# A change to a kernel

A Trainium2 kernel in raw Bass. Each change is traced through the code before it is run; then its result is given, and at the end why.

## The inputs

From the reference program:

~~~python
D_MODEL = 1024
BATCH = 1
SEQ = 2048
DEPTH = 1
DEC_BATCH = 8
DEC_SEQ = 16
PAST_LEN = 1024
CHUNK = 64
D_MIX = D_MODEL
D_A = D_MIX // 2
A_GROUPS = 4
A_GROUP_DIM = D_A // A_GROUPS
GMLP_CHUNK = 128
D_B = D_MIX - D_A
B_HEADS = 8
B_HEAD_DIM = D_B // B_HEADS
CONV_WIDTH = 4
LRU_C = 8.0
N_GROUPS = 4
EXPERTS_PER_GROUP = 8
N_EXPERTS = N_GROUPS * EXPERTS_PER_GROUP
TOP_K_INNER = 2
D_EXPERT = D_MODEL // 2
MOE_BLOCK = 128
EPS = 1e-6
kernel_name = "hymba_gmlp_rglru_hier_moe_stream_step"
~~~

The reference program's inputs, by name, type and shape:

~~~text
x_prompt: float32 [1, 2048, 1024]
x_sample: float32 [8, 16, 1024]
state_conv: float32 [1, 8, 3, 512]
state_rglru: float32 [1, 8, 512]
norm1_g: float32 [1, 1024]
w_in: float32 [1, 1024, 2048]
gmlp_ln_g: float32 [1, 512]
gmlp_ln_b: float32 [1, 512]
gmlp_w_s: float32 [1, 4, 128, 128]
gmlp_b_s: float32 [1, 4, 128]
conv_w: float32 [1, 4, 512]
conv_b: float32 [1, 512]
lru_w_a: float32 [1, 8, 64, 64]
lru_b_a: float32 [1, 8, 64]
lru_w_x: float32 [1, 8, 64, 64]
lru_b_x: float32 [1, 8, 64]
lru_lambda: float32 [1, 512]
w_out: float32 [1, 1024, 1024]
norm2_g: float32 [1, 1024]
router_group_w: float32 [1, 1024, 4]
router_group_b: float32 [1, 4]
router_expert_w: float32 [1, 1024, 32]
router_expert_b: float32 [1, 32]
expert_w_gate: float32 [1, 32, 1024, 512]
expert_w_up: float32 [1, 32, 1024, 512]
expert_w_down: float32 [1, 32, 512, 1024]
final_norm_g: float32 [1024]
~~~

## The kernel

This version passes the check below. Parts that the changes do not touch are left out, as marked.

~~~python
from contextlib import ExitStack
import concourse.bass as bass
from concourse import mybir
ALU = mybir.AluOpType
ACT = mybir.ActivationFunctionType
AX = mybir.AxisListType
F32 = mybir.dt.float32
U32 = mybir.dt.uint32
I32 = mybir.dt.int32
BF16 = mybir.dt.bfloat16
P = 128
D = 1024
KD = D // P
DA = 512
NC = DA // P
GT = 2
G = GT * P
SEQ = 2048
NPG = SEQ // G
STREAMS, FRAMES = 8, 16
NTOK = SEQ + STREAMS * FRAMES
NTILE = NTOK // P
TAPS = 4
NG, EPG = 4, 8
NE = NG * EPG
DE = 512
KE = DE // P
SIZES = (180, 156, 140, 132, 128)
CH = SIZES[0]
R1 = CH - P
RT = 64
CPE = -(-NTOK // CH)
SLOTS = CPE * CH
TMIN = 66
NW = NE + 1
EPS = 1e-6
GELU_C = 0.7978845608028654
BANKS = 8
BANK = 512
N_PAD = 96
RG = 4
LH = P // 2
# ... lines 43 to 49 stand in the diff
            per = [0] * BANKS
            fresh = 0
            for job in jobs:
                job, _, same = job.partition("@")
                b = self.where[name, same][0] if same else fresh % BANKS
# ... lines 55 to 61 stand in the diff
    def before(self, seg, it, job):
        b, u = self.where[seg, job]
        return it * self.per[seg][b] + (self.first[seg][b] + u)
def group_jobs(tiles, prev, ahead, plain=False):
# ... lines 66 to 76 left out
PAIRS = range(KD // 2)
JOBS = PsumJobs([
    ("start", 1, ["gb0", "gb1"] + [f"xT{j}" for j in range(4)]),
    ("first", 1, group_jobs(GT, 0, GT, True)),
    ("loop", NPG - 2, group_jobs(GT, GT, GT)),
# ... lines 82 to 91 stand in the diff
            return t
        return (g - 1) * 2 * GT + GT + t
# ... lines 94 to 96 left out
def hymba_step(nc, a):
    with ExitStack() as ctx:
        def sb(name, shape, dt=F32):
            return ctx.enter_context(nc.sbuf_tensor(name, shape, dt))
        def sem(name):
            return ctx.enter_context(nc.semaphore(name))
        acc = nc.dram_tensor("acc_rows", [NTOK, DW], F32).ap()
        mixed = nc.dram_tensor("w_mixed", [3, P, 4 * BANK], F32).ap()
        h2_rows = nc.dram_tensor("h2_rows", [NTOK, D], F32).ap()
        table = nc.dram_tensor("slot_table", [NE * SLOTS + CH, 2], U32).ap()
        w_in = sb("w_in_sb", [P, KD * 2048])
        w_out = sb("w_out_sb", [P, KD * D])
# ... lines 109 to 140 left out
        ident = sb("ident", [P, P])
        before = sb("before", [P, P], BF16)
        each = sb("each", [P, P], BF16)
        ones = sb("ones", [P, len(SIZES) * NW])
# ... lines 145 to 173 left out
        count = sb("count", [P, NW])
# ... lines 175 to 189 left out
        pairs = sb("pairs", [P, len(SIZES) + 1])
        diag = vn[:, 1, 0:2 * P].rearrange("p (i n) -> p i n", i=2)
        plan = sb("plan", [1, 2 * P + len(SIZES) + 1], I32)
        idx_in = sb("idx_in", [P, 2, 2], U32)
        idx_out = sb("idx_out", [P, 2, 2], U32)
        idx_nx = sb("idx_nx", [P, 2, 2], U32)
# ... lines 196 to 201 left out
        wg_e = [x.rearrange("p (k f) -> p k f", k=KD) for x in (w_in[:, 0:o], w_in[:, 3 * o:4 * o])]
        wu_e = [x.rearrange("p (k f) -> p k f", k=KD)
                for x in (w_in[:, o:2 * o], rows_m[:].rearrange("p a t d -> p (a t d)"))]
        wd_e = [x.rearrange("p (f d) -> p f d", f=KE)
                for x in (w_in[:, 2 * o:3 * o], cols_m[:].rearrange("p a k n -> p (a k n)"))]
        xg = ri[:].rearrange("p a b c -> p (a b c)").rearrange("p (h d) -> p h d", h=2)
        gate_f = gate_m[:].rearrange("p i a b -> p (i a b)")
# ... lines 209 to 216 stand in the diff
        o += KE * CH
# ... lines 218 to 223 stand in the diff
        tinit = aT.rearrange("p a b -> p (a b)")[:, 0:2 * CH].bitcast(U32).rearrange("p (n t) -> p n t", t=2)
        ps = [ctx.enter_context(nc.psum_tensor(f"ps{b}", [P, BANK], F32)) for b in range(BANKS)]
# ... lines 226 to 261 left out
        q_ready = sem("q_ready")
# ... lines 263 to 269 left out
        h2_stored = [sem(f"h2_stored{t}") for t in range(GT)]
# ... lines 271 to 274 left out
        scattered = sem("scattered")
# ... lines 276 to 282 left out
        diag_ready = sem("diag_ready")
        plan_ready = sem("plan_ready")
        w_loaded = [[sem(f"w_loaded{i}{x}") for x in ("gu", "d")] for i in range(2)]
        ix_loaded = sem("ix_loaded")
# ... lines 287 to 293 stand in the diff
        tok_link = sem("tok_link")
        tok_ready = sem("tok_ready")
        ia_ready = sem("ia_ready")
        oy_ready = sem("oy_ready")
        part_loaded = sem("part_loaded")
        part_stored = sem("part_stored")
        added = sem("added")
        iy_ready = sem("iy_ready")
        ysq_ready = sem("ysq_ready")
        yms_ready = sem("yms_ready")
        yrs_ready = sem("yrs_ready")
        yfin_ready = sem("yfin_ready")
# ... lines 306 to 311 stand in the diff
        def wait_full(eng, seg, it, job):
            eng.wait_ge(psum_full[JOBS.bank(seg, job)], JOBS.before(seg, it, job) + 1)
            return ps[JOBS.bank(seg, job)]
        def wait_free(eng, seg, it, job):
            wait(eng, psum_read[JOBS.bank(seg, job)], JOBS.before(seg, it, job))
            return ps[JOBS.bank(seg, job)]
        def wait_out(eng, seg, it, job):
            eng.wait_ge(psum_read[JOBS.bank(seg, job)], JOBS.before(seg, it, job) + 1)
        def full(seg, job):
            return psum_full[JOBS.bank(seg, job)]
        def read(seg, job):
            return psum_read[JOBS.bank(seg, job)]
        pads = iter(range(N_PAD))
        def carry(eng):
            n = next(pads)
# ... lines 327 to 333 stand in the diff
        block = ctx.enter_context(nc.Block())
        @block.sync
        def _(sp):
# ... lines 337 to 346 left out
            early = [
# ... lines 348 to 476 left out
            def gate_up(e, i):
                for dst, src in ((wg_e[i], a["w_gate"]), (wu_e[i], a["w_up"])):
                    sp.dma_start(dst, src.rearrange("e (k p) f -> e p k f", p=P)[bass.ds(e, 1)]
                                 .rearrange("a p k f -> p (a k) f")).then_inc(w_loaded[i][0], 16)
            def down(e, i):
                sp.dma_start(wd_e[i], a["w_down"].rearrange("e (f p) d -> e p f d", p=P)[bass.ds(e, 1)]
                             .rearrange("a p f d -> p (a f) d")).then_inc(w_loaded[i][1], 16)
            gate_up(0, 0)
            down(0, 0)
            group("last", 0, NPG, 0, 1)
            sp.wait_ge(xn_ready, GT * NPG + 1)
# ... lines 488 to 501 stand in the diff
                    gate_up(e, i)
                    wait_full(sp, "chunk", q + i - 2, "rs")
                    down(e, i)
            sp.wait_ge(state_out, 16 * (NC + 4))
            for t in range(GT):
                n = NPG + (t == 0)
                sp.wait_ge(acc_stored[t], 16 * n)
                sp.wait_ge(h2_stored[t], 16 * n)
        @block.gpsimd
        def _(pool):
            def made(ins, s=const_pool):
                ins.then_inc(s, 1)
            pool.nop().then_inc(pay_free, 1)
# ... lines 515 to 560 left out
            def scatter(n, t):
                pool.wait_ge(slot_ready, n + 1)
                carry(pool)
                for k in range(2):
                    pool.indirect_dma_start(table, bass.IndirectOffsetOnAxis(ap=slot[:, t, k:k + 1], axis=0),
                                            pay[:, t, k, :], None).then_inc(scattered, 16)
            def mix():
                wait_full(pool, "first", 0, "o11")
                nc.gpsimd.tensor_tensor(w_flat[3], w_flat[2], w_flat[3], ALU.subtract).then_inc(mix_ready, 1)
                nc.gpsimd.tensor_tensor(w_flat[2], w_flat[0], w_flat[2], ALU.subtract).then_inc(mix_ready, 1)
                pool.wait_ge(mix_ready, 1)
# ... lines 572 to 577 stand in the diff
                    carry(pool)
# ... lines 579 to 581 left out
                for t in range(ahead):
# ... lines 583 to 588 stand in the diff
                    pool.wait_ge(scattered, 16 * 2 * GT * g)
                    pool.nop().then_inc(pay_free, 1)
# ... lines 591 to 598 left out
            pool.wait_ge(scattered, 16 * 2 * NTILE)
# ... lines 600 to 636 stand in the diff
                                            bass.IndirectOffsetOnAxis(ap=idx_out[0:n, h, 0:1], axis=0),
                                            bounds_check=NTOK - 1, oob_is_err=False).then_inc(part_loaded, 16)
            def roots(n):
                pool.wait_ge(ysq_ready, 2 * n + 3)
# ... lines 641 to 651 stand in the diff
                                            yfin[h], None,
                                            bounds_check=NTOK - 1, oob_is_err=False).then_inc(y_stored, 16)
            def row_numbers(n):
# ... lines 655 to 666 stand in the diff
                    pool.indirect_dma_start(acc, bass.IndirectOffsetOnAxis(ap=idx_a[0:r, h, 0:1], axis=0),
                                            ysb[0:r, h, :], None,
                                            bounds_check=NTOK - 1, oob_is_err=False).then_inc(part_stored, 16)
                if more:
# ... lines 671 to 693 stand in the diff
            carried(7 * chunks + 2)
            roots(chunks)
# ... lines 696 to 703 stand in the diff
                n = tiles * P
                pe.wait_ge(xn_ready, have)
                for j in range(4):
                    bank = wait_free(pe, seg, it, f"xT{j}")
                    for kk in range(2):
                        for t in range(tiles):
                            mm = pe.transpose(bank[:, kk * n + t * P:kk * n + (t + 1) * P],
                                              xa[:, t, (2 * j + kk) * P:(2 * j + kk + 1) * P], ident[:])
                    mm.then_inc(full(seg, f"xT{j}"), 1)
            def group(seg, it, g, tiles, prev, ahead):
                n = tiles * P
                def channels(kind, lo, p):
                    bank = wait_free(pe, seg, it, f"{kind}{p}")
                    for cc in range(2):
                        col = lo + (2 * p + cc) * P
                        for k in range(KD):
                            mm = pe.matmul(bank[:, cc * n:(cc + 1) * n], w_in_v[:, k, col:col + P], hT[:, k, 0:n],
# ... lines 721 to 859 left out
            def count_places(seg, it, tiles, gp):
                bank = wait_free(pe, seg, it, "pf")
                n = tiles * NE
                pe.wait_ge(hot_ready, gp * GT + tiles)
                pe.matmul(bank[:, 0:n], before[:], picked[:, 0:tiles, :], start=True, stop=True)
                mm = pe.matmul(bank[:, n:2 * n], each[:], picked[:, 0:tiles, :], start=True, stop=True)
                mm.then_inc(full(seg, "pf"), 1)
# ... lines 867 to 872 left out
            for h in range(2):
                bank = wait_free(pe, "start", 0, f"gb{h}")
                pe.matmul(bank[:, :], ones[0:1, 0:P], g1row[:, h * BANK:(h + 1) * BANK], start=True, stop=True)\
                    .then_inc(full("start", f"gb{h}"), 1)
# ... lines 877 to 879 left out
            wait_out(pe, "start", 0, "xT3")
# ... lines 881 to 883 left out
            with pe.Fori(1, NPG - 1) as g:
                group("loop", g - 1, g, GT, GT, GT)
            group("final", 0, NPG - 1, GT, GT, 1)
# ... lines 887 to 898 stand in the diff
                    bank = wait_free(pe, seg, q, f"xT{j}")
                    for k in range(2):
                        for h, n in enumerate((P, TMIN) if size > P else (P,)):
                            at = k * (BANK // 2) + h * P
# ... lines 903 to 922 stand in the diff
                def token_rows(job, lo, n):
                    bank = wait_free(pe, "chunk", q, job)
                    for f in range(KE):
                        mm = pe.matmul(bank[:, 0:n], hTm[:, f, 0:P], wd_e[i][:, f, lo:lo + n],
                                       start=(f == 0), stop=(f == KE - 1))
                    mm.then_inc(full("chunk", job), 1)
                token_rows("m0", 0, BANK)
                if size == P:
                    token_rows("m1", BANK, BANK // 2)
# ... lines 932 to 948 stand in the diff
        def _(act):
            def h2_columns(seg, it, t, gp, sq_n):
                if seg != "tail":
                    act.wait_ge(sq_ready, sq_n)
                for i, half in enumerate("ab"):
                    bank = wait_full(act, seg, it, f"h2T{t}{half}")
                    nc.scalar.copy(h2T[:, 4 * i:4 * i + 4, :], bank[:, :].rearrange("p (k n) -> p k n", k=4))\
                        .then_inc(read(seg, f"h2T{t}{half}"), 1)
            def halves(seg, it, t):
                bank = wait_full(act, seg, it, f"lp{t}")
                nc.scalar.copy(lgT[:], bank[:, 0:P]).then_inc(read(seg, f"lp{t}"), 1)
            def router_exp(t, gp):
                act.wait_ge(dv_ready, gp * GT + t + 1)
                nc.scalar.activation(dv[:, t, 0:NG + 1], dv[:, t, 0:NG + 1], ACT.Exp).then_inc(dve_exp, 1)
# ... lines 963 to 1039 left out
            nc.scalar.activation(lamt[:, 2], lamt[:, 1], ACT.Ln, bias=ones[:, 0:1]).then_inc(act_link, 1)
# ... lines 1041 to 1045 left out
            act.wait_ge(sq_ready, squares(NPG, "x1", 0))
            h2_columns("tail", 0, 0, NPG, 0)
# ... lines 1048 to 1054 stand in the diff
                    nc.scalar.copy(xTm[:, 2 * j:2 * j + 2, 0:size], bank[:, :].rearrange("p (x n) -> p x n", x=2)[:, :, 0:size])\
                        .then_inc(read(seg, f"xT{j}"), 1)
            def row_squares(n):
# ... lines 1058 to 1064 stand in the diff
                for f in range(KE):
                    if f == KE - 1:
                        row_squares(q)
# ... lines 1068 to 1085 stand in the diff
        def _(dve):
            V = nc.vector
            def linked(s):
# ... lines 1089 to 1091 left out
                def link(ins):
                    state[1] += 1
                    ins.then_inc(s, 1)
# ... lines 1095 to 1099 left out
            start_p, plink, plan_n = linked(dve_plan)
# ... lines 1101 to 1273 left out
                    V.tensor_copy(both, ps[JOBS.bank(seg, "p1")][:, :]).then_inc(read(seg, "p1"), 1)
# ... lines 1275 to 1337 left out
            def assign(seg, it, tiles, gp):
                bank = places
                wait_out(dve, seg, it, "pf")
                for t in range(tiles):
# ... lines 1342 to 1359 left out
                    ins = V.tensor_tensor(count[:, 0:NE], count[:, 0:NE], bank[:, NE * (tiles + t):NE * (tiles + t + 1)], ALU.add)
                    ins.then_inc(count_ready, 1)
                    dve.wait_ge(count_ready, gp * GT + t + 1)
                    assert assign_n[1] == ASSIGN, assign_n[1]
            group("first", 0, 0, GT, 0, GT)
            dve.wait_ge(const_pool, 9)
            with dve.Fori(1, NPG - 1) as g:
# ... lines 1367 to 1375 stand in the diff
            plink(V.tensor_scalar(whole[:], whole[:], 1.5 * 2 ** 23, None, ALU.add))
            plink(V.tensor_scalar(whole[:], whole[:], -1.5 * 2 ** 23, None, ALU.add))
            plink(V.scalar_tensor_tensor(out=rest[:], in0=whole[:], scalar=-float(CH), in1=count[:],
                                         op0=ALU.mult, op1=ALU.add))
# ... lines 1380 to 1385 stand in the diff
            plink(V.tensor_tensor(nch[:, 0, 0:1], over[:, last, 0:1], whole[:, 0:1], ALU.add))
            plink(V.tensor_scalar(nch[:, 0, 0:1], nch[:, 0, 0:1], 1.0, None, ALU.max))
            plink(V.reduce_sum(pq[:, 4:4 + last], nch[:, 1:, 0:NE], AX.X))
# ... lines 1389 to 1392 left out
            for k in range(1, len(SIZES)):
                V.scalar_tensor_tensor(out=cslot[:, k], in0=whole[:], scalar=float(CH), in1=ebase[:],
                                       op0=ALU.mult, op1=ALU.add)
# ... lines 1396 to 1401 stand in the diff
            V.tensor_scalar(flat(cslot), flat(cslot), pq[:, 2:3], None, ALU.add)
            plink(V.tensor_tensor(flat(mine[:, 0]), flat(mine[:, 0]), flat(mine[:, 1]), ALU.subtract))
            plink(V.tensor_tensor_reduce(flat(mine[:, 1]), flat(mine[:, 0]), flat(cslot), 1.0, 0.0, ALU.mult, ALU.add,
                                         pq[:, 1:2]))
            for k in range(len(SIZES)):
                ins = V.tensor_tensor(mine[:, 1, k], mine[:, 0, k], iota32[:], ALU.mult)
            plink(ins)
            plink(V.reduce_sum(pq[:, 0:1], flat(mine[:, 1]), AX.X))
            plink(V.tensor_scalar(pq[:, 0:1], pq[:, 0:1], float(NE - 1), None, ALU.min))
# ... lines 1411 to 1434 stand in the diff
                                       op0=ALU.mult, op1=ALU.add).then_inc(oy_ready, 1)
                wait(dve, read("chunk", "m0"), JOBS.before("chunk", n, "xT0"))
                wait(dve, read("chunk", "m1"), JOBS.before("chunk", n, "xT1"))
                wait(dve, read("chunk", "rs"), JOBS.before("chunk", n, "xT2"))
                for h, r in enumerate(half_rows):
# ... lines 1440 to 1479 stand in the diff
def kernel(**inputs):
    import numpy as np
# ... lines 1482 to 1510 left out
    rows = lambda v: np.moveaxis(v, (1, 0), (-2, -1)).reshape(*v.shape[2:], DA)
# ... lines 1512 to 1515 left out
~~~

## The check

Each version is built for the chip and then run in the instruction-level simulator with its race detector on. The run must end, and the outputs must be finite and agree with the reference within bounds. A version can fail by a data race, a semaphore race, a deadlock, NaN or inf, wrong values, a read of memory that it has not written, or a refusal by the build. The simulator fills memory that was never written with NaN and refuses most reads of bytes that still belong to an earlier tile.

## Change 1, to the kernel above

~~~diff
--- before.py
+++ after.py
@@ -43,7 +43,7 @@
 DW = D + 16
 FAR = 65536
 class PsumJobs:
-    def __init__(self, segments):
+    def __init__(self, segments, begins):
         self.first, self.per, self.where = {}, {}, {}
         done = [0] * BANKS
         for name, times, jobs in segments:
@@ -55,7 +55,7 @@
                 fresh += not same
                 self.where[name, job] = (b, per[b])
                 per[b] += 1
-            self.first[name], self.per[name] = list(done), per
+            self.first[name], self.per[name] = [d - begins.get(name, 0) * p for d, p in zip(done, per)], per
             done = [d + times * p for d, p in zip(done, per)]
     def bank(self, seg, job):
         return self.where[seg, job][0]
@@ -82,10 +82,10 @@
     ("final", 1, group_jobs(GT, GT, 1)),
     ("last", 1, group_jobs(1, GT, 0, True)),
     ("tail", 1, ["h2T0a", "h2T0b", "lg0", "pf"]),
-    ("plan", 1, ["plan"]),
-    ("pre", 1, [f"xT{j}" for j in PAIRS]),
+    ("early", 1, [f"gu{f}" for f in range(KE)] + [f"p{j}" for j in PAIRS] + ["m0@p0", "m1@p1", "plan@p2", "l0@p3",
+     "l1@gu0", "lgu@gu1", "lh@gu2", "rs@gu3"] + [f"xT{j}@p{j}" for j in PAIRS]),
     ("chunk", 1, [f"gu{f}" for f in range(KE)] + [f"xT{j}" for j in PAIRS] + ["m0@xT0", "m1@xT1", "rs@xT2"]),
-])
+], {"chunk": 1})
 def squares(g, what, t):
     if what == "in":
         if isinstance(g, int) and g == 0:
@@ -209,8 +209,8 @@
         part = gate_f[:, 0:2 * DW].rearrange("p (h d) -> p h d", h=2)
         yfin = [gate_f[:, 2 * DW:2 * DW + D], xcT[0:R1].rearrange("p a b -> p (a b)")]
         o = 0
-        xTm = w_out[:, o:o + KD * CH].rearrange("p (k n) -> p k n", k=KD)
-        o += KD * CH
+        xTm = w_out[:, o:o + KD * (P + RT)].rearrange("p (k n) -> p k n", k=KD)
+        o += KD * (P + RT)
         hTm = w_out[:, o:o + KE * (P + RT)].rearrange("p (k n) -> p k n", k=KE)
         o += KE * (P + RT)
         sg = w_out[:, o:o + KE * CH].rearrange("p (k n) -> p k n", k=KE)
@@ -218,6 +218,9 @@
         ysb = w_out[:, o:o + 2 * DW].rearrange("p (h d) -> p h d", h=2)
         o += 2 * DW
         junk = w_out[:, o:o + D]
+        o += D
+        hrow = w_out[:, o:o + DE]
+        sgl = sg.rearrange("p k n -> p (k n)")[RT:, 0:DE]
         half_rows = (P, R1)
         g1row = vn[0:1].rearrange("p t d -> p (t d)")
         none_yet = aT.rearrange("p a b -> p (a b)")[:, 2 * CH:2 * CH + NTILE * (DW - D)]
@@ -287,7 +290,6 @@
         xg_loaded = sem("xg_loaded")
         sg_ready = sem("sg_ready")
         nx_loaded = sem("nx_loaded")
-        none_loaded = sem("none_loaded")
         io_ready = sem("io_ready")
         zeroed = sem("zeroed")
         marks_ready = sem("marks_ready")
@@ -306,6 +308,8 @@
         y_stored = sem("y_stored")
         moe_carry = sem("moe_carry")
         fg_loaded = sem("fg_loaded")
+        floor_ready = sem("floor_ready")
+        sgl_ready = sem("sgl_ready")
         def wait(eng, s, value):
             if not (isinstance(value, int) and value <= 0):
                 eng.wait_ge(s, value)
@@ -327,7 +331,7 @@
             return eng.tensor_tensor(pad[:, n:n + 1], mhalf[:, 0:1], mhalf[:, 0:1], ALU.mult)
         N_CONST = 12
         def size_ends(eng):
-            return [0] + [eng.value_load(plan[0:1, 2 * P + k:2 * P + k + 1], min_val=2 * k + 2, max_val=P - 2)
+            return [0] + [eng.value_load(plan[0:1, 2 * P + k:2 * P + k + 1], min_val=2 * k + 4, max_val=P - 2)
                           for k in range(len(SIZES))]
         def rest_width(size):
             return RT // 2 if size - P <= RT // 2 else RT
@@ -488,14 +492,24 @@
             sp.dma_start(g1b[:], a["final_g"].broadcast_to([P, D])).then_inc(fg_loaded, 16)
             sp.wait_ge(acc_stored[0], 16 * (NPG + 1))
             sp.wait_ge(h2_stored[0], 16 * (NPG + 1))
-            wait_out(sp, "plan", 0, "plan")
-            chunks = sp.value_load(plan[0:1, 2 * P + len(SIZES) - 1:2 * P + len(SIZES)], min_val=2 * len(SIZES), max_val=P - 2)
+            wait_out(sp, "early", 0, "plan")
+            chunks = sp.value_load(plan[0:1, 2 * P + len(SIZES) - 1:2 * P + len(SIZES)], min_val=2 * len(SIZES) + 2, max_val=P - 2)
             def expert(q):
                 return sp.value_load(plan[0:1, bass.ds(q, 1)], min_val=0, max_val=NE - 1)
             e = expert(1)
             gate_up(e, 1)
             down(e, 1)
-            with sp.Fori(2, chunks, 2) as q:
+            e = expert(2)
+            wait_full(sp, "early", 0, "lgu")
+            gate_up(e, 0)
+            wait_full(sp, "early", 0, "rs")
+            down(e, 0)
+            e = expert(3)
+            wait_full(sp, "chunk", 1, f"gu{KE - 1}")
+            gate_up(e, 1)
+            wait_full(sp, "chunk", 1, "rs")
+            down(e, 1)
+            with sp.Fori(4, chunks, 2) as q:
                 for i in range(2):
                     e = expert(q + i)
                     wait_full(sp, "chunk", q + i - 2, f"gu{KE - 1}")
@@ -572,6 +586,19 @@
                 nc.gpsimd.tensor_tensor(w_flat[0], w_flat[0], w_flat[3], ALU.subtract).then_inc(mix_ready, 1)
                 pool.wait_ge(mix_ready, 3)
                 nc.gpsimd.tensor_tensor(w_flat[1], w_flat[1], w_flat[0], ALU.subtract).then_inc(mix_ready, 1)
+            def gather(h, tokens=NTOK):
+                n = half_rows[h]
+                pool.indirect_dma_start(xg[0:n, h, :], None, h2_rows[0:tokens],
+                                        bass.IndirectOffsetOnAxis(ap=idx_in[0:n, h, 0:1], axis=0),
+                                        bounds_check=tokens - 1, oob_is_err=False).then_inc(xg_loaded, 16)
+            def early_rows():
+                pool.wait_ge(scattered, 16 * 2 * GT * NPG)
+                pool.dma_start(idx_in[:, 0, :], table[0:P]).then_inc(ix_loaded, 16)
+                for t in range(GT):
+                    pool.wait_ge(h2_stored[t], 16 * NPG)
+                pool.wait_ge(q_ready, NPG + 1)
+                pool.wait_ge(ix_loaded, 16)
+                gather(0, SEQ)
             def group(g, tiles, prev, ahead):
                 for t in range(tiles):
                     pool.wait_ge(var_ready, g * GT + t + 1)
@@ -583,6 +610,8 @@
                     root(t, squares(g + 1, "in", t))
                 for t in range(prev):
                     scatter((g - 1) * GT + t, t)
+                if ahead == 0:
+                    early_rows()
                 for t in range(tiles):
                     root(GT + t, squares(g, "x1", t))
                 if prev:
@@ -600,37 +629,35 @@
             def load_index_at(row, dst, s):
                 pool.dma_start(dst[:, 0, :], table[bass.ds(row, P)]).then_inc(s, 16)
                 pool.dma_start(dst[0:R1, 1, :], table[P:][bass.ds(row, R1)]).then_inc(s, 16)
-            def gather():
-                for h, n in enumerate(half_rows):
-                    pool.indirect_dma_start(xg[0:n, h, :], None, h2_rows,
-                                            bass.IndirectOffsetOnAxis(ap=idx_in[0:n, h, 0:1], axis=0),
-                                            bounds_check=NTOK - 1, oob_is_err=False).then_inc(xg_loaded, 16)
-            load_index_at(0, idx_in, ix_loaded)
+            pool.dma_start(idx_in[0:R1, 1, :], table[P:CH]).then_inc(ix_loaded, 16)
             load_index_at(0, idx_nx, nx_loaded)
             for t in range(GT):
                 pool.wait_ge(h2_stored[t], 16 * (NPG + (t == 0)))
                 pool.wait_ge(acc_stored[t], 16 * (NPG + (t == 0)))
             wait_full(pool, "last", 0, "o01")
             pool.wait_ge(ix_loaded, 32)
-            gather()
-            wait_out(pool, "plan", 0, "plan")
-            chunks = pool.value_load(plan[0:1, 2 * P + len(SIZES) - 1:2 * P + len(SIZES)], min_val=2 * len(SIZES), max_val=P - 2)
-            final_q = pool.value_load(plan[0:1, 2 * P + len(SIZES):2 * P + len(SIZES) + 1], min_val=2 * len(SIZES) - 1, max_val=P - 3)
+            gather(1)
+            wait_out(pool, "early", 0, "plan")
+            chunks = pool.value_load(plan[0:1, 2 * P + len(SIZES) - 1:2 * P + len(SIZES)], min_val=2 * len(SIZES) + 2, max_val=P - 2)
+            final_q = pool.value_load(plan[0:1, 2 * P + len(SIZES):2 * P + len(SIZES) + 1], min_val=2 * len(SIZES) + 1, max_val=P - 3)
             def load_index(q, dst, s):
                 row = pool.value_load(plan[0:1, bass.ds(q + P, 1)], min_val=0, max_val=NE * SLOTS)
                 load_index_at(row, dst, s)
             def carried(n):
                 pool.wait_ge(moe_carry, n)
                 carry(pool).then_inc(moe_carry, 1)
+            def gather_rows():
+                for h in range(2):
+                    gather(h)
             pool.wait_ge(xg_loaded, 32)
             load_index(1, idx_in, ix_loaded)
             pool.wait_ge(ix_loaded, 64)
-            wait_full(pool, "pre", 0, "xT3")
-            gather()
+            wait_full(pool, "early", 0, "p3")
+            wait_full(pool, "early", 0, "l1")
+            gather_rows()
             load_index_at(0, idx_y, y_stored)
-            load_index_at(NE * SLOTS, idx_out, none_loaded)
             pool.nop().then_inc(yrs_ready, 1)
-            pool.nop().then_inc(moe_carry, 1)
+            pool.nop().then_inc(moe_carry, 5)
             def fetch_rows():
                 for h, n in enumerate(half_rows):
                     pool.indirect_dma_start(part[0:n, h, :], None, acc,
@@ -641,11 +668,11 @@
                 carried(7 * n + 3)
                 nc.gpsimd.tensor_scalar(rstd[:, 0:2], ssq[:, 0:2], 1.0 / D, EPS, ALU.mult,
                                         ALU.add).then_inc(yms_ready, 1)
-                pool.wait_ge(yms_ready, n + 1)
+                pool.wait_ge(yms_ready, n)
                 nc.gpsimd.tensor_tensor(rstd[:, 0:2], rstd[:, 0:2], mhalf[:, 0:2], ALU.pow).then_inc(yrs_ready, 1)
             def store_rows(n, c):
-                pool.wait_ge(iy_ready, n + 1)
-                pool.wait_ge(yfin_ready, 2 * n + 2)
+                pool.wait_ge(iy_ready, n)
+                pool.wait_ge(yfin_ready, 2 * n)
                 carried(c)
                 for h, r in enumerate(half_rows):
                     pool.indirect_dma_start(a["y"], bass.IndirectOffsetOnAxis(ap=idx_y[0:r, h, 0:1], axis=0),
@@ -655,12 +682,22 @@
                 nc.gpsimd.tensor_copy(tok2[:, :, 0:1], idx_out[:, :, 0:1]).then_inc(tok_link, 1)
                 pool.wait_ge(tok_link, n + 1)
                 nc.gpsimd.tensor_tensor(tok2[:, :, 1:2], tok2[:, :, 0:1], far[:], ALU.add).then_inc(tok_ready, 1)
-            pool.wait_ge(marks_ready, 3)
-            pool.wait_ge(none_loaded, 32)
-            fetch_rows()
-            row_numbers(0)
+            def next_rows(q, c):
+                pool.wait_ge(nx_loaded, 32 * q + 32)
+                carried(c)
+                nc.gpsimd.tensor_copy(idx_out[:], idx_nx[:]).then_inc(io_ready, 1)
+                pool.wait_ge(io_ready, q + 1)
+                carried(c + 1)
+                fetch_rows()
+                row_numbers(q)
+            def more_rows(q, seg, c):
+                pool.wait_ge(ix_loaded, 32 * q + 96)
+                wait_full(pool, seg, q, "xT3")
+                carried(c)
+                gather_rows()
+                load_index(q + 1, idx_nx, nx_loaded)
             def finish(q, more):
-                pool.wait_ge(ia_ready, q + 1)
+                pool.wait_ge(ia_ready, q)
                 for h, r in enumerate(half_rows):
                     pool.wait_ge(added, 2 * q + 1 + h)
                     carried(7 * q + 1 + h)
@@ -671,23 +708,19 @@
                     pool.wait_ge(xg_loaded, 32 * q + 64)
                     load_index(q + 2, idx_in, ix_loaded)
                 roots(q)
-                pool.wait_ge(nx_loaded, 32 * q + 32)
-                pool.wait_ge(part_stored, 32 * q + 32)
-                carried(7 * q + 4)
-                nc.gpsimd.tensor_copy(idx_out[:], idx_nx[:]).then_inc(io_ready, 1)
-                pool.wait_ge(io_ready, q + 1)
-                carried(7 * q + 5)
-                fetch_rows()
-                row_numbers(q + 1)
+                pool.wait_ge(part_stored, 32 * q)
+                next_rows(q, 7 * q + 4)
                 if more:
-                    pool.wait_ge(ix_loaded, 32 * q + 96)
-                    wait_full(pool, "chunk", q, "xT3")
-                carried(7 * q + 6)
-                if more:
-                    gather()
-                    load_index(q + 1, idx_nx, nx_loaded)
+                    more_rows(q, "chunk", 7 * q + 6)
+                else:
+                    carried(7 * q + 6)
                 store_rows(q, 7 * q + 7)
-            with pool.Fori(0, final_q) as q:
+            pool.wait_ge(marks_ready, 3)
+            pool.wait_ge(xg_loaded, 64)
+            load_index(2, idx_in, ix_loaded)
+            next_rows(0, 5)
+            more_rows(0, "early", 7)
+            with pool.Fori(1, final_q) as q:
                 finish(q, True)
             finish(final_q, False)
             carried(7 * chunks + 1)
@@ -696,8 +729,8 @@
             store_rows(chunks, 7 * chunks + 4)
             pool.wait_ge(xg_loaded, 32 * chunks + 32)
             pool.wait_ge(nx_loaded, 32 * chunks)
-            pool.wait_ge(part_stored, 32 * chunks)
-            pool.wait_ge(y_stored, 32 * chunks + 64)
+            pool.wait_ge(part_stored, 32 * final_q)
+            pool.wait_ge(y_stored, 32 * chunks + 32)
         @block.tensor
         def _(pe):
             def inputs(seg, it, tiles, have):
@@ -887,12 +920,6 @@
             group("last", 0, NPG, 1, GT, 0)
             turn("tail", 0, 0, NPG)
             logits("tail", 0, 0)
-            count_places("tail", 0, 1, NPG)
-            bank = wait_free(pe, "plan", 0, "plan")
-            pe.wait_ge(diag_ready, 1)
-            for i in range(2):
-                mm = pe.matmul(bank[:, i * P:(i + 1) * P], ones[:, 0:P], diag[:, i, :], start=True, stop=True)
-            mm.then_inc(full("plan", "plan"), 1)
             def columns(seg, q, n, size):
                 pe.wait_ge(xg_loaded, 32 * n + 32)
                 for j in PAIRS:
@@ -903,20 +930,82 @@
                             mm = pe.transpose(bank[:, at:at + n], xg[0:n, h, (2 * j + k) * P:(2 * j + k + 1) * P],
                                               ident[0:n, 0:n])
                     mm.then_inc(full(seg, f"xT{j}"), 1)
-            columns("pre", 0, 0, CH)
-            wait_out(pe, "plan", 0, "plan")
+            def gate_up(seg, q, i, f, size):
+                bank = wait_free(pe, seg, q, f"gu{f}")
+                for m, w in enumerate((wg_e[i], wu_e[i])):
+                    for k in range(KD):
+                        mm = pe.matmul(bank[:, m * CH:m * CH + size], w[:, k, f * P:(f + 1) * P],
+                                       xTm[:, k, 0:size],
+                                       start=(k == 0), stop=(k == KD - 1))
+                mm.then_inc(full(seg, f"gu{f}"), 1)
+            def rest_rows(seg, q, i, size):
+                bank = wait_free(pe, seg, q, "rs")
+                w = rest_width(size)
+                n = D * w // P
+                for f in range(KE):
+                    for x in range(P // w):
+                        mm = pe.matmul(bank[x * w:(x + 1) * w, 0:n], hTm[:, f, P:P + w], wd_e[i][:, f, x * n:(x + 1) * n],
+                                       start=(f == 0), stop=(f == KE - 1))
+                mm.then_inc(full(seg, "rs"), 1)
+            def early_chunk():
+                pe.wait_ge(xg_loaded, 16)
+                for j in PAIRS:
+                    bank = wait_free(pe, "early", 0, f"p{j}")
+                    for k in range(2):
+                        mm = pe.transpose(bank[:, k * P:(k + 1) * P], xg[:, 0, (2 * j + k) * P:(2 * j + k + 1) * P], ident[:])
+                    mm.then_inc(full("early", f"p{j}"), 1)
+                pe.wait_ge(w_loaded[0][0], 32)
+                wait_out(pe, "early", 0, "p3")
+                gate_up("early", 0, 0, 0, P)
+                count_places("tail", 0, 1, NPG)
+                for f in range(1, KE):
+                    gate_up("early", 0, 0, f, P)
+                wait_out(pe, "early", 0, f"gu{KE - 1}")
+                pe.wait_ge(w_loaded[0][1], 16)
+                for x in range(2):
+                    rows = wait_free(pe, "early", 0, f"m{x}")
+                    for f in range(KE):
+                        if x == 0 and f == 2:
+                            bank = wait_free(pe, "early", 0, "plan")
+                            pe.wait_ge(diag_ready, 1)
+                            for i in range(2):
+                                mm = pe.matmul(bank[:, i * P:(i + 1) * P], ones[:, 0:P], diag[:, i, :], start=True, stop=True)
+                            mm.then_inc(full("early", "plan"), 1)
+                        mm = pe.matmul(rows[:, :], hTm[:, f, 0:P], wd_e[0][:, f, x * BANK:(x + 1) * BANK],
+                                       start=(f == 0), stop=(f == KE - 1))
+                    mm.then_inc(full("early", f"m{x}"), 1)
+                pe.wait_ge(xg_loaded, 32)
+                for j in range(2):
+                    bank = wait_free(pe, "early", 0, f"l{j}")
+                    for k in range(4):
+                        kk = 4 * j + k
+                        mm = pe.transpose(bank[:, k * TMIN:(k + 1) * TMIN], xg[0:TMIN, 1, kk * P:(kk + 1) * P],
+                                          ident[0:TMIN, 0:TMIN])
+                    mm.then_inc(full("early", f"l{j}"), 1)
+                bank = wait_free(pe, "early", 0, "lgu")
+                wait_out(pe, "early", 0, "l0")
+                wait_out(pe, "early", 0, "l1")
+                for k in range(KD):
+                    for m, w in enumerate((wg_e[0], wu_e[0])):
+                        mm = pe.matmul(bank[m * RT:(m + 1) * RT, :], xTm[:, k, P:P + RT], w[:, k, :],
+                                       start=(k == 0), stop=(k == KD - 1))
+                mm.then_inc(full("early", "lgu"), 1)
+                columns("early", 0, 1, CH)
+                bank = wait_free(pe, "early", 0, "lh")
+                wait_out(pe, "early", 0, "lgu")
+                for f in range(KE):
+                    mm = pe.transpose(bank[:, f * TMIN:(f + 1) * TMIN], hrow[0:TMIN, f * P:(f + 1) * P], ident[0:TMIN, 0:TMIN])
+                mm.then_inc(full("early", "lh"), 1)
+                wait_out(pe, "early", 0, "lh")
+                rest_rows("early", 0, 0, CH)
+                wait_out(pe, "early", 0, "xT3")
+            early_chunk()
+            wait_out(pe, "early", 0, "plan")
             ends = size_ends(pe)
-            wait_out(pe, "pre", 0, "xT3")
             def chunk(q, i, size):
                 pe.wait_ge(w_loaded[i][0], 16 * (q - i) + 32)
                 for f in range(KE):
-                    bank = wait_free(pe, "chunk", q, f"gu{f}")
-                    for m, w in enumerate((wg_e[i], wu_e[i])):
-                        for k in range(KD):
-                            mm = pe.matmul(bank[:, m * CH:m * CH + size], w[:, k, f * P:(f + 1) * P],
-                                           xTm[:, k, 0:size],
-                                           start=(k == 0), stop=(k == KD - 1))
-                    mm.then_inc(full("chunk", f"gu{f}"), 1)
+                    gate_up("chunk", q, i, f, size)
                 columns("chunk", q, q + 1, size)
                 wait_out(pe, "chunk", q, f"gu{KE - 1}")
                 pe.wait_ge(w_loaded[i][1], 8 * (q - i) + 16)
@@ -932,17 +1021,11 @@
                     token_rows("rs", BANK + BANK // 2, BANK // 2)
                 else:
                     token_rows("m1", BANK, BANK)
-                    bank = wait_free(pe, "chunk", q, "rs")
-                    w = rest_width(size)
-                    n = D * w // P
-                    for f in range(KE):
-                        for x in range(P // w):
-                            mm = pe.matmul(bank[x * w:(x + 1) * w, 0:n], hTm[:, f, P:P + w], wd_e[i][:, f, x * n:(x + 1) * n],
-                                           start=(f == 0), stop=(f == KE - 1))
-                    mm.then_inc(full("chunk", "rs"), 1)
+                    rest_rows("chunk", q, i, size)
                 wait_out(pe, "chunk", q, "xT3")
+            chunk(1, 1, CH)
             for k, size in enumerate(SIZES):
-                with pe.Fori(ends[k], ends[k + 1], 2) as q:
+                with pe.Fori(ends[k] if k else 2, ends[k + 1], 2) as q:
                     for i in range(2):
                         chunk(q + i, i, size)
         @block.scalar
@@ -1048,7 +1131,6 @@
             wait_out(act, "last", 0, "o01")
             wait_full(act, "last", 0, "u1")
             square(xr[:, 0], GT, squares(NPG, "x1", 0), hT.rearrange("p k n -> p (k n)")[:, 0:D])
-            router_exp(0, NPG)
             def x_columns(seg, q, size):
                 for j in PAIRS:
                     bank = wait_full(act, seg, q, f"xT{j}")
@@ -1058,7 +1140,7 @@
                 for h, r in enumerate(half_rows):
                     act.wait_ge(added, 2 * n + 1 + h)
                     act.wait_ge(ysq_ready, 2 * n + 1 + h)
-                    act.wait_ge(yrs_ready, n + 1)
+                    act.wait_ge(yrs_ready, n)
                     nc.scalar.activation(junk[0:r], ysb[0:r, h, 0:D], ACT.Square, accum_out=ssq[0:r, h:h + 1])\
                         .then_inc(ysq_ready, 1)
             def chunk(q, size):
@@ -1068,18 +1150,39 @@
                     bank = wait_full(act, "chunk", q, f"gu{f}")
                     nc.scalar.activation(sg[:, f, 0:size], bank[:, 0:size], ACT.Silu).then_inc(sg_ready, 1)
                 x_columns("chunk", q, size)
-                act.wait_ge(part_stored, 32 * q + 32)
-                act.wait_ge(yfin_ready, 2 * q + 2)
+                act.wait_ge(part_stored, 32 * q)
+                act.wait_ge(yfin_ready, 2 * q)
                 for x in range(2):
-                    bank = wait_full(act, "chunk", q, f"m{x}")
-                    n = BANK // 2 if x and size == P else BANK
-                    nc.scalar.copy(ysb[:, 0, x * BANK:x * BANK + n], bank[:, 0:n]).then_inc(read("chunk", f"m{x}"), 1)
-            act.nop().then_inc(ysq_ready, 1)
-            x_columns("pre", 0, CH)
-            wait_out(act, "plan", 0, "plan")
+                    token_rows("chunk", q, x, BANK // 2 if x and size == P else BANK)
+            def token_rows(seg, q, x, n):
+                bank = wait_full(act, seg, q, f"m{x}")
+                nc.scalar.copy(ysb[:, 0, x * BANK:x * BANK + n], bank[:, 0:n]).then_inc(read(seg, f"m{x}"), 1)
+            def early_chunk():
+                for j in PAIRS:
+                    bank = wait_full(act, "early", 0, f"p{j}")
+                    nc.scalar.copy(xTm[:, 2 * j:2 * j + 2, 0:P], bank[:, 0:2 * P].rearrange("p (x n) -> p x n", x=2))\
+                        .then_inc(read("early", f"p{j}"), 1)
+                router_exp(0, NPG)
+                for f in range(KE):
+                    bank = wait_full(act, "early", 0, f"gu{f}")
+                    nc.scalar.activation(sg[:, f, 0:P], bank[:, 0:P], ACT.Silu).then_inc(sg_ready, 1)
+                for j in range(2):
+                    bank = wait_full(act, "early", 0, f"l{j}")
+                    nc.scalar.copy(xTm[:, 4 * j:4 * j + 4, P:CH],
+                                   bank[:, 0:4 * TMIN].rearrange("p (x n) -> p x n", x=4)[:, :, 0:R1])\
+                        .then_inc(read("early", f"l{j}"), 1)
+                for x in range(2):
+                    token_rows("early", 0, x, BANK)
+                bank = wait_full(act, "early", 0, "lgu")
+                wait_out(act, "early", 0, f"gu{KE - 1}")
+                nc.scalar.activation(sgl, bank[0:RT, :], ACT.Silu).then_inc(sgl_ready, 1)
+                x_columns("early", 0, CH)
+            act.nop().then_inc(ysq_ready, 3)
+            early_chunk()
+            wait_out(act, "early", 0, "plan")
             ends = size_ends(act)
             for k, size in enumerate(SIZES):
-                with act.Fori(ends[k], ends[k + 1]) as q:
+                with act.Fori(ends[k] if k else 1, ends[k + 1]) as q:
                     chunk(q, size)
             row_squares(ends[-1])
         @block.vector
@@ -1367,9 +1470,17 @@
                 group("loop", g - 1, g, GT, GT, GT)
             group("final", 0, NPG - 1, GT, GT, 1)
             group("last", 0, NPG, 1, GT, 0)
+            V.tensor_scalar(count[:, 0:1], count[:, 0:1], float(P), None, ALU.max).then_inc(floor_ready, 1)
             choose("tail", 0, 0, NPG)
             take_places("tail", 0, 1)
+            dve.wait_ge(floor_ready, 1)
             assign("tail", 0, 1, NPG)
+            def gated(seg, q, f, size):
+                bank = ps[JOBS.bank(seg, f"gu{f}")]
+                dve.wait_ge(sg_ready, KE * q + f + 1)
+                V.tensor_tensor(hTm[:, f, 0:size], bank[:, CH:CH + size], sg[:, f, 0:size], ALU.mult)\
+                    .then_inc(read(seg, f"gu{f}"), 1)
+            gated("early", 0, 0, P)
             start_p(0)
             last = len(SIZES) - 1
             plink(V.tensor_scalar(whole[:], count[:], -(CH - 1) / 2, 1.0 / CH, ALU.add, ALU.mult))
@@ -1380,6 +1491,7 @@
             for k, size in enumerate(SIZES[1:] + (0,)):
                 ins = V.tensor_scalar(over[:, k], rest[:], float(size), None, ALU.is_gt)
             plink(ins)
+            gated("early", 0, 1, P)
             V.tensor_tensor(nch[:, 0], over[:, 0], whole[:], ALU.add)
             plink(V.tensor_tensor(nch[:, 1:], over[:, 1:], over[:, 0:len(SIZES) - 1], ALU.subtract))
             V.memset(nch[:, 1:, 0:1], 0.0)
@@ -1396,6 +1508,7 @@
             plink(V.tensor_tensor(flat(cstart), flat(cend[:]), flat(nch[:]), ALU.subtract))
             plink(V.scalar_tensor_tensor(out=flat(cslot), in0=flat(cstart), scalar=-float(CH), in1=flat(cslot),
                                          op0=ALU.mult, op1=ALU.add))
+            gated("early", 0, 2, P)
             V.tensor_scalar(flat(mine[:, 0]), flat(cstart), pcol[:, 0:1], None, ALU.is_le)
             V.tensor_scalar(pq[:, 2:3], pcol[:], float(CH), None, ALU.mult)
             plink(V.tensor_scalar(flat(mine[:, 1]), flat(cend[:]), pcol[:, 0:1], None, ALU.is_le))
@@ -1411,24 +1524,26 @@
             plink(V.tensor_scalar(pairs[:, 0:len(SIZES)], cend[:, :, NE], 0.5, 0.25, ALU.mult, ALU.add))
             plink(V.tensor_scalar(pairs[:, 0:last + 1], pairs[:, 0:last + 1], 1.5 * 2 ** 23, None, ALU.add))
             plink(V.tensor_scalar(pairs[:, 0:last + 1], pairs[:, 0:last + 1], -1.5 * 2 ** 23, 2.0, ALU.add, ALU.mult))
+            plink(V.tensor_scalar(pairs[:, 0:1], pairs[:, 0:1], 4.0, None, ALU.max))
             for k in range(1, len(SIZES)):
                 plink(V.scalar_tensor_tensor(out=pairs[:, k:k + 1], in0=pairs[:, k - 1:k], scalar=2.0,
                                              in1=pairs[:, k:k + 1], op0=ALU.add, op1=ALU.max))
             V.tensor_scalar(pairs[:, last + 1:], pairs[:, last:last + 1], -1.0, None, ALU.add)
+            gated("early", 0, 3, P)
             plink(V.reduce_sum(pq[:, 3:4], flat(mine[:, 0]), AX.X))
             plink(V.tensor_scalar(pq[:, 3:4], pq[:, 3:4], -float(NE * SLOTS), float(NE * SLOTS), ALU.mult, ALU.add))
             plink(V.tensor_tensor(pq[:, 1:2], pq[:, 1:2], pq[:, 3:4], ALU.add))
             V.tensor_scalar(diag[:, 0], ident[:], pq[:, 0:1], None, ALU.mult)
             V.tensor_scalar(diag[:, 1], ident[:], pq[:, 1:2], None, ALU.mult).then_inc(diag_ready, 1)
-            bank = wait_full(dve, "plan", 0, "plan")
+            bank = wait_full(dve, "early", 0, "plan")
             V.tensor_copy(plan[0:1, 2 * P:2 * P + len(SIZES) + 1], pairs[0:1]).then_inc(plan_ready, 1)
             dve.wait_ge(plan_ready, 1)
-            V.tensor_copy(plan[0:1, 0:2 * P], bank[0:1, 0:2 * P]).then_inc(read("plan", "plan"), 1)
-            wait_out(dve, "plan", 0, "plan")
+            V.tensor_copy(plan[0:1, 0:2 * P], bank[0:1, 0:2 * P]).then_inc(read("early", "plan"), 1)
+            wait_out(dve, "early", 0, "plan")
             ends = size_ends(dve)
             def add_rows(n):
-                dve.wait_ge(part_loaded, 32 * n + 32)
-                dve.wait_ge(tok_ready, n + 1)
+                dve.wait_ge(part_loaded, 32 * n)
+                dve.wait_ge(tok_ready, n)
                 V.scalar_tensor_tensor(out=idx_a[:], in0=part[:, :, D:D + 1], scalar=float(FAR), in1=tok2[:, :, 0:1],
                                        op0=ALU.mult, op1=ALU.add).then_inc(ia_ready, 1)
                 V.scalar_tensor_tensor(out=offy[:], in0=part[:, :, D:D + 1], scalar=-float(FAR), in1=tok2[:, :, 1:2],
@@ -1440,40 +1555,51 @@
                     V.scalar_tensor_tensor(out=ysb[0:r, h, 0:D], in0=ysb[0:r, h, 0:D],
                                            scalar=idx_out[0:r, h, 1:2].bitcast(F32), in1=part[0:r, h, 0:D], op0=ALU.mult, op1=ALU.add).then_inc(added, 1)
             def norm_rows(n):
-                dve.wait_ge(y_stored, 32 * n + 32)
-                dve.wait_ge(oy_ready, n + 1)
+                dve.wait_ge(y_stored, 32 * n)
+                dve.wait_ge(oy_ready, n)
                 V.tensor_copy(idx_y[:, :, 0:1], offy[:]).then_inc(iy_ready, 1)
-                dve.wait_ge(yrs_ready, n + 2)
+                dve.wait_ge(yrs_ready, n + 1)
                 for h, r in enumerate(half_rows):
                     V.scalar_tensor_tensor(out=yfin[h], in0=ysb[0:r, h, 0:D], scalar=rstd[0:r, h:h + 1],
                                            in1=g1b[0:r], op0=ALU.mult, op1=ALU.mult).then_inc(yfin_ready, 1)
             def chunk(q, size):
                 for f in range(KE):
-                    bank = ps[JOBS.bank("chunk", f"gu{f}")]
-                    dve.wait_ge(sg_ready, KE * q + f + 1)
-                    V.tensor_tensor(hTm[:, f, 0:size], bank[:, CH:CH + size], sg[:, f, 0:size], ALU.mult)\
-                        .then_inc(read("chunk", f"gu{f}"), 1)
+                    gated("chunk", q, f, size)
                     if f == 1:
                         add_rows(q)
                 norm_rows(q)
-                dve.wait_ge(part_stored, 32 * q + 32)
+                dve.wait_ge(part_stored, 32 * q)
                 dve.wait_ge(ysq_ready, 2 * q + 3)
-                dve.wait_ge(yfin_ready, 2 * q + 2)
-                bank = wait_full(dve, "chunk", q, "rs")
+                dve.wait_ge(yfin_ready, 2 * q)
                 if size == P:
+                    bank = wait_full(dve, "chunk", q, "rs")
                     V.tensor_copy(ysb[:, 0, D - BANK // 2:D], bank[:, 0:BANK // 2]).then_inc(read("chunk", "rs"), 1)
                 else:
-                    w = rest_width(size)
-                    n = D * w // P
-                    for x in range(P // w):
-                        ins = V.tensor_copy(ysb[0:size - P, 1, x * n:(x + 1) * n], bank[x * w:x * w + size - P, 0:n])
-                    ins.then_inc(read("chunk", "rs"), 1)
+                    rest_rows("chunk", q, size)
+            def rest_rows(seg, q, size):
+                bank = wait_full(dve, seg, q, "rs")
+                w = rest_width(size)
+                n = D * w // P
+                for x in range(P // w):
+                    ins = V.tensor_copy(ysb[0:size - P, 1, x * n:(x + 1) * n], bank[x * w:x * w + size - P, 0:n])
+                ins.then_inc(read(seg, "rs"), 1)
+            def early_chunk():
+                bank = wait_full(dve, "early", 0, "lgu")
+                dve.wait_ge(sgl_ready, 1)
+                V.tensor_tensor(hrow[0:RT], bank[RT:, :], sgl, ALU.mult).then_inc(read("early", "lgu"), 1)
+                bank = wait_full(dve, "early", 0, "lh")
+                V.tensor_copy(hTm[:, :, P:CH], bank[:, 0:KE * TMIN].rearrange("p (f n) -> p f n", f=KE)[:, :, 0:R1])\
+                    .then_inc(read("early", "lh"), 1)
+                rest_rows("early", 0, CH)
+                wait_out(dve, "early", 0, "rs")
             V.memset(ysb[:, :, D:], 1.0).then_inc(marks_ready, 1)
             V.memset(part[:, :, D:], 0.0).then_inc(marks_ready, 1)
             V.memset(far[:], float(FAR)).then_inc(marks_ready, 1)
+            dve.nop().then_inc(added, 2)
+            early_chunk()
             dve.wait_ge(fg_loaded, 16)
             for k, size in enumerate(SIZES):
-                with dve.Fori(ends[k], ends[k + 1]) as q:
+                with dve.Fori(ends[k] if k else 1, ends[k + 1]) as q:
                     chunk(q, size)
             add_rows(ends[-1])
             norm_rows(ends[-1])
~~~

### Trace

1. Hunks in order.
- `PsumJobs` takes `begins`; `first` becomes done minus begins times per.
- Segments "plan" and "pre" go; "early" comes, and "chunk" begins at 1.
- `xTm` widens to 192 columns per k; `hrow` and `sgl` are new views.
- Semaphores: `none_loaded` out; `floor_ready` and `sgl_ready` in. `size_ends` minima rise by 2.
- SP: weight loads for chunks 2 and 3 are peeled.
- Pool: `early_rows` inside the group with ahead 0, split gathers, shifted counts, chunk 0 peeled.
- PE: `early_chunk` with p, gu, m, plan, l, lgu, xT, lh and rs.
- ACT and DVE: matching early parts, `floor_ready`, `gated`, counts moved by one.

2. PSUM map. `fresh` restarts per segment: early gu0-3 take banks 0-3 and p0-3 take 4-7. The aliases give m0=4, m1=5, plan=6, l0=7, l1=0, lgu=1, lh=2, rs=3, xT0-3=4-7. Uses per bank are 2,2,2,2,3,3,3,3. PE issues bank 4 as p0,m0,xT0; bank 6 as p2,plan,xT2; bank 7 as p3,l0,xT3; bank 0 as gu0,l1. These agree with the listed order. Chunk 1 yields per + (done - per) + u = done + u, so numbering continues correctly. The tail's pf is bank 3, and PE issues it before gu3, also bank 3.

3. Space in `w_out`, 8192 columns: 1536+768+720+2080+1024+512 = 6640. It fits. ACT first writes `xTm` after p0 is full. MATMULs complete in program order, so every earlier read of `w_out` by PE is finished.

4. Does PE's `wait_ge(xg_loaded, 16)` mix increments of two gathers? `gather(1)` follows `scattered` 16*2*17. That needs the tail scatter, hence DVE's `assign("tail")`, hence pf. PE issues pf after its wait for 16. The second gather therefore cannot be in flight at that wait. Likewise `early_rows` waits `ix_loaded` 16 before the next index load, and totals then run 32, 64, 96.

5. Is the early index list final? Sixteen tiles give 16*2*16 = 512, exactly `16 * 2 * GT * NPG`. Tile 16 could enter slots 0..127 if expert 0 had fewer than 128 entries. `count[:, 0:1]` is raised to 128 and `floor_ready` awaited before `assign("tail")`, so it lands at 128 or above. With count 128, whole = round(38.5/180) = 0 and later lines force one 180-wide chunk. The gather reads `h2_rows[0:2048]` only, disjoint from the tail's store. `take_places` stands before the floor wait; its body is left out. `assign` holds the printed `count` update.

6. May the gather overwrite `xg`, an alias of `ri`, during the last group? The former guard was the o01 wait. Now half 0 is guarded by `q_ready` at NPG+1, the ninth value. The producer and the readers of `ri` are in left-out lines. If q is the last reader of `ri[:, 0]`, that half of the alias is free. Half 1 keeps the o01 wait. No printed line refutes this.

7. Deadlock walk. Pool's early gather depends on q and on stored h2 of groups 0-7. PE then makes p0-3, ACT copies them, DVE finishes `choose`, ACT runs `router_exp`, PE pf is met, and gu3 obtains bank 3. DVE passes gated 0-3 and raises `diag_ready`; the plan matmul sits inside m0's group but in another bank. PE's m1, l0, l1 need no read of m0. ACT waits l0, l1, then m0, m1, lgu, xT. PE's xT0 waits for m0's read, already before that in ACT order. Pool's chunk 1 gather needs p3 and l1 full plus the plan, all before xT. DVE's lgu multiply needs `sgl_ready`; lh then follows. No cycle appears.

8. Row half of chunk 0. lgu reads `xTm` 128:192, of which 180:192 holds old weights: written and finite, affecting only rows 52-63. lh transposes `hrow[0:66]`; rows 64-65 are old `w_out` data, and only 0:52 of each block is copied. `sgl` overlays sg partitions 64-127, columns 0:512; ACT waits for gu3's read first. DVE's inputs both start at partition 64. Chunk 1's `sg` writes follow PE work after its wait for lgu's read. rs uses w=64, n=512, with the two outputs in separate quadrants.

9. SP: chunk 2 gate weights wait for lgu, down for rs. Chunk 3 waits for chunk 1. The loop from 4 waits q-2. PE at q=2 wants `w_loaded[0][0]` 64, the second pair. At q=1, i=1 it wants 32.

10. `moe_carry`: starts at 5; `next_rows(0,5)` takes it to 7, `more_rows` to 8. `finish(1)` uses 8,9, roots 10, next 11,12, more 13, store 14, leaving 15 = 7*2+1. The last trip leaves 7*chunks+1, as the tail expects.

11. Row pipeline. After `fetch_rows` for chunk 0, `part_loaded` is 32 and `tok_ready` 1, as `add_rows(1)` asks. `added` starts at 2, so `row_squares(1)` waits 3 and 4. `ysq_ready` starts at 3 and reaches 5, roots(1)'s need. `yrs_ready` goes 1 then 2, matching `n + 1`. `yms_ready` is 1. `y_stored` is 32 from the index load, then 32 per store: the end is 32*chunks+32. `part_stored` ends at 32*final_q. A middle trip q=5 wants part_stored 160, supplied by finishes 1-5.

12. Does `add_rows(1)` see chunk 0's `ysb`? m0 and m1 precede xT0 and xT1 reads in ACT, whose counts it awaits. Early rs sits in bank 3, not bank 6, but DVE's `wait_out(dve, "early", 0, "rs")` closes that.

13. Plan bounds. `pairs` for class 0 is at least 4 and each later end adds 2: 4,6,8,10,12, equal to the new minima. Peeled chunk 1 is always class 0. `idx_nx` is loaded with chunk 0 first, copied under `nx_loaded` 32, and reloaded after `io_ready`. `next_rows(0)` also runs after `marks_ready` 3.

14. No failure is found. The riskiest new access is the early gather into `xg[:, 0]` over `ri`; `pool.wait_ge(q_ready, NPG + 1)` is the closing line, its meaning resting on unseen code. A data race there is the main alternative. The forecast is a pass.

Verdict before the run: it passes the check (chance of passing: 77 in 100).

### Result

The version passed the check. It also gave the right result on a Trainium2 chip.

## Why change 1 passed

A near version was refused by the build:

~~~text
negative_wait: it waits on a semaphore against a negative constant, or a register that may be negative, for which a chip waits for ever: leave such a wait out: ['Activation_tmp_4483', 'Activation_tmp_4538', 'Activation_tmp_4593', 'Activation_tmp_4648', 'Activation_tmp_4688', 'Pool_tmp_1040', 'Pool_tmp_1044', 'Pool_tmp_1053', 'Pool_tmp_1076', 'Pool_tmp_967', 
~~~

From that version to this one (the hunks that bear on the fault; 2 others are left out):

~~~diff
--- before.py
+++ after.py
@@ -658,5 +658,5 @@
             load_index_at(0, idx_y, y_stored)
             pool.nop().then_inc(yrs_ready, 1)
-            pool.nop().then_inc(moe_carry, 1)
+            pool.nop().then_inc(moe_carry, 5)
             def fetch_rows():
                 for h, n in enumerate(half_rows):
@@ -665,6 +665,6 @@
                                             bounds_check=NTOK - 1, oob_is_err=False).then_inc(part_loaded, 16)
             def roots(n):
-                pool.wait_ge(ysq_ready, 2 * n + 1)
-                carried(7 * n - 1)
+                pool.wait_ge(ysq_ready, 2 * n + 3)
+                carried(7 * n + 3)
                 nc.gpsimd.tensor_scalar(rstd[:, 0:2], ssq[:, 0:2], 1.0 / D, EPS, ALU.mult,
                                         ALU.add).then_inc(yms_ready, 1)
@@ -700,6 +700,6 @@
                 pool.wait_ge(ia_ready, q)
                 for h, r in enumerate(half_rows):
-                    pool.wait_ge(added, 2 * q - 1 + h)
-                    carried(7 * q - 3 + h)
+                    pool.wait_ge(added, 2 * q + 1 + h)
+                    carried(7 * q + 1 + h)
                     pool.indirect_dma_start(acc, bass.IndirectOffsetOnAxis(ap=idx_a[0:r, h, 0:1], axis=0),
                                             ysb[0:r, h, :], None,
@@ -710,25 +710,25 @@
                 roots(q)
                 pool.wait_ge(part_stored, 32 * q)
-                next_rows(q, 7 * q)
+                next_rows(q, 7 * q + 4)
                 if more:
-                    more_rows(q, "chunk", 7 * q + 2)
+                    more_rows(q, "chunk", 7 * q + 6)
                 else:
-                    carried(7 * q + 2)
-                store_rows(q, 7 * q + 3)
+                    carried(7 * q + 6)
+                store_rows(q, 7 * q + 7)
             pool.wait_ge(marks_ready, 3)
             pool.wait_ge(xg_loaded, 64)
             load_index(2, idx_in, ix_loaded)
-            next_rows(0, 1)
-            more_rows(0, "early", 3)
+            next_rows(0, 5)
+            more_rows(0, "early", 7)
             with pool.Fori(1, final_q) as q:
                 finish(q, True)
             finish(final_q, False)
-            carried(7 * chunks - 3)
-            carried(7 * chunks - 2)
+            carried(7 * chunks + 1)
+            carried(7 * chunks + 2)
             roots(chunks)
-            store_rows(chunks, 7 * chunks)
+            store_rows(chunks, 7 * chunks + 4)
             pool.wait_ge(xg_loaded, 32 * chunks + 32)
             pool.wait_ge(nx_loaded, 32 * chunks)
-            pool.wait_ge(part_stored, 32 * chunks - 32)
+            pool.wait_ge(part_stored, 32 * final_q)
             pool.wait_ge(y_stored, 32 * chunks + 32)
         @block.tensor
@@ -1139,6 +1139,6 @@
             def row_squares(n):
                 for h, r in enumerate(half_rows):
-                    act.wait_ge(added, 2 * n - 1 + h)
-                    act.wait_ge(ysq_ready, 2 * n - 1 + h)
+                    act.wait_ge(added, 2 * n + 1 + h)
+                    act.wait_ge(ysq_ready, 2 * n + 1 + h)
                     act.wait_ge(yrs_ready, n)
                     nc.scalar.activation(junk[0:r], ysb[0:r, h, 0:D], ACT.Square, accum_out=ssq[0:r, h:h + 1])\
@@ -1178,5 +1178,5 @@
                 nc.scalar.activation(sgl, bank[0:RT, :], ACT.Silu).then_inc(sgl_ready, 1)
                 x_columns("early", 0, CH)
-            act.nop().then_inc(ysq_ready, 1)
+            act.nop().then_inc(ysq_ready, 3)
             early_chunk()
             wait_out(act, "early", 0, "plan")
@@ -1570,5 +1570,5 @@
                 norm_rows(q)
                 dve.wait_ge(part_stored, 32 * q)
-                dve.wait_ge(ysq_ready, 2 * q + 1)
+                dve.wait_ge(ysq_ready, 2 * q + 3)
                 dve.wait_ge(yfin_ready, 2 * q)
                 if size == P:
@@ -1596,4 +1596,5 @@
             V.memset(part[:, :, D:], 0.0).then_inc(marks_ready, 1)
             V.memset(far[:], float(FAR)).then_inc(marks_ready, 1)
+            dve.nop().then_inc(added, 2)
             early_chunk()
             dve.wait_ge(fg_loaded, 16)
~~~

Chunk 0 is peeled, so the pipelined stages now run from 1: `pool.Fori(1, final_q)` and the ACT and DVE loops with `ends[k] if k else 1`. The place easiest to break is the renumbering of their counters.

The near version began `moe_carry` and `ysq_ready` at 1 and `added` at 0, and subtracted: `2 * q - 1 + h`, `7 * q - 3 + h`, `2 * n - 1 + h`, `7 * n - 1`. For q = 1 these give 1, 4, 1 and 6, so no real trip waits below zero. The build still refused them: its rule, from the message, covers "a register that may be negative". The part of the message shown names only Activation and Pool temporaries, not source lines.

This version seeds the counters instead: `pool.nop().then_inc(moe_carry, 5)`, `act.nop().then_inc(ysq_ready, 3)`, `dve.nop().then_inc(added, 2)`. The carry waits rise by 4 and the `added` and `ysq_ready` waits by 2, so these waits subtract nothing. `32 * chunks - 32` becomes `32 * final_q`, the same number. Start and wait move together: `finish(1)` first waits for `added` at 3, the seed of 2 plus the first add of `add_rows(1)`, and for carry at 8, which `next_rows(0, 5)` and `more_rows(0, "early", 7)` leave.

The near diff also narrows the early gather to `h2_rows[0:tokens]`; the message says nothing about it.

The trace in hindsight. The forecast was right. Steps 10 and 11 decided it: carry 5 to 8 to 15, `added` 3 and 4, and `ysq_ready` 3 to 5 all recount. The gap is that no step asked whether a register wait could be taken as negative, the fault the near version shows; the trace found the seeds consistent without saying why they exist. Step 6 rested on left-out lines for `q_ready` and the readers of `ri`; the pass shows no race the simulator detects there, and the chip run gave right values. Step 5 also left the body of `take_places` unseen. The named alternative, a race on `xg[:, 0]`, did not appear in the check.

To carry over. When a peeled first trip shifts a pipeline's semaphore counts, check not only that seeds and waits agree but that no register wait subtracts a constant the builder may take below zero, even where no real trip waits below zero.
